# A change to a kernel

A Trainium2 kernel in Tile. Each change is traced through the code before it is run; then its result is given, and at the end why.

## The inputs

From the reference program:

~~~python
D_MODEL = 1024
BATCH = 1
SEQ = 256
DEPTH = 1
GRID_W = 64
CTX_LEN = 256
MLA_HEADS = 8
MLA_Q_RANK = 256
MLA_KV_RANK = 256
MLA_NOPE = 64
MLA_ROPE = 32
MLA_V = 64
MLA_SCALE = (MLA_NOPE + MLA_ROPE) ** -0.5
Q_BLOCK = 128
RET_HEADS = 4
RET_DK = 128
RET_DV = 128
RET_CHUNK = 128
D_FF = 2816
CONV_WIDTH = 3
ROPE_BASE = 10000.0
EPS = 1e-6
MLA_WIDTH = MLA_HEADS * MLA_V
RET_WIDTH = RET_HEADS * RET_DV
MIX_WIDTH = MLA_WIDTH + RET_WIDTH
IN_SIZES = (MLA_Q_RANK, MLA_KV_RANK, MLA_ROPE, RET_HEADS * RET_DK, RET_HEADS * RET_DK, RET_WIDTH, RET_WIDTH)
IN_SPLITS = tuple(int(v) for v in np.cumsum(IN_SIZES)[:-1])
IN_COLS = int(sum(IN_SIZES))
DEPTH_2 = 2
N_A_LAYERS = DEPTH_2 // 2
N_B_LAYERS = DEPTH_2 - N_A_LAYERS
CHUNK = 128
GMLP_WIDTH = 2 * D_MODEL
GMLP_GROUPS = 16
GMLP_GROUP_DIM = GMLP_WIDTH // GMLP_GROUPS
N_HEADS = 16
HEAD_DIM = D_MODEL // N_HEADS
FFN_HIDDEN = -(-8 * D_MODEL // (3 * 256)) * 256
_drawn_inputs = setup_inputs
def setup_inputs(seed=0):
    out = dict(first_inputs(seed))
    for name, value in second_inputs(seed + 1).items():
        if name != "x":
            out[name + "_2"] = value
    return out
def setup_inputs(seed=0):
    import zlib
    import numpy as np
    out = dict(_drawn_inputs(seed))
    spreads = {}
    factors = {'g_norm1': 8.0,
     'g_q': 8.0,
     'w_uq': 2.672,
     'g_kv': 8.0,
     'g_ret': 8.0,
     'g_norm2': 8.0,
     'conv_b': 8.0,
     'g_final': 2.728,
     'ada_b_2': 2.688,
     'pre_mix_g_2': 3.007,
     'post_ffn_g_2': 2.966,
     'a_b_in_2': 64.0,
     'a_ln_g_2': 56.347,
     'a_ln_b_2': 64.0,
     'kv_ada_b_2': 8.0,
     'kv_norm_g_2': 4.241,
     'k_norm_g_2': 8.0,
     'b_q_norm_g_2': 7.738,
     'post_mix_g_2': 5.688,
     'a_b_s_2': 7.993}
    for name, (base, spread) in spreads.items():
        noise = np.random.default_rng([zlib.crc32(name.encode()), seed]).standard_normal(out[name].shape)
        drawn = base * np.exp(spread * noise) if base else spread * noise
        out[name] = __import__('jax').numpy.asarray(drawn.astype(out[name].dtype))
    for name, factor in factors.items():
        out[name] = (out[name] * factor).astype(out[name].dtype)
    return out
~~~

## The kernel

This version passes the check below. Parts that the changes do not touch are left out, as marked.

~~~python
from collections import deque
from contextlib import ExitStack
import numpy as np
import concourse.bass as bass
import concourse.tile as tile
from concourse import mybir
F32 = mybir.dt.float32
F32R = mybir.dt.float32r
BF16 = mybir.dt.bfloat16
AF = mybir.ActivationFunctionType
ALU = mybir.AluOpType
AX = mybir.AxisListType
P = 128
D = 1024
KD = 8
T = 256
EPS = 1e-6
DFF = 2816
KF = 22
MLA_SCALE = 96.0 ** -0.5
NEG = -1.0e30
U4 = 1056
WMAX = 1040
R_RAW = 5
R_W = 7
L_W = 5
TAIL = 4
HEAD = 3
SPLIT_W = 4
SPLIT_J = 4
CUT = 2
V_SHARE = 0.93
V_LAG = 0.5
V_BACK = 3000
V_FORE = 6000
V_STEP = 600
A_LAG = 2
N_U4 = 18
N_U2 = 6
N_A = 3
ORDER = (
    "gt1", "B_f1", "A_f1", "B_m0", "A_m0", "B_f02", "gt2", "A_f02", "g_m0", "B_kv", "A_kv", "B_m1", "A_m1", "g_f0",
    "B_f12", "A_f12", "g_m1", "g_f1",
)
PACE = dict(
    rq=3, b=7, rk=12, rv=14, rg=15, uq=15, ukv=16, wo=29, fa0=30, fg0=35, fa1=38, fg1=41, fa2=43, fg2=45, dn=64, v0=64,
    v1=65, u0=67, u1=71, ao=80, sg00=86, su00=92, sg01=98, su01=105, sg02=109, su02=113, dn0=126, vf=127, k=131, q=135,
    g=139, fo=140, sg10=141, su10=142, sg11=143, su11=144, sg12=144, su12=144, dn1=144,
)
_COLS = [
    ("c", 1024), ("c_ctx", 1024), ("c_2", 1024), ("g_norm1", 1024), ("b_ada", 6144),
    ("g_norm2", 1024), ("pre_mix_g_2", 2048), ("pre_ffn_g_2", 2048), ("ada_b_2", 12288),
    ("kv_norm_g_2", 1024), ("kv_ada_b_2", 2048), ("g_q", 256), ("g_kv", 256),
    ("conv_w", 3 * 2 * DFF), ("conv_b", 2 * DFF), ("a_b_in_2", 4096), ("a_ln_g_2", 2048),
    ("a_ln_b_2", 2048),
]
_COFF = {}
_n = 0
for _name, _len in _COLS:
    _COFF[_name] = _n
    _n += _len // P
NPACK = _n
def _consts():
    p = np.arange(P)
    ident = np.eye(P, dtype=np.float32)
    m01 = (p[:, None] <= p[None, :]).astype(np.float32)
    nm = np.where(p[None, :] <= p[:, None], 0.0, NEG).astype(np.float32)
    ca = np.concatenate([ident, m01, nm], axis=1)
    t = np.arange(T)
    def angles(pos, dim):
        inv = np.float32(10000.0) ** (-np.arange(0, dim, 2, dtype=np.float32) / np.float32(dim))
        return pos.astype(np.float32)[:, None] * inv.astype(np.float32)[None, :]
    def tables(ang):
        c, s = np.cos(ang.astype(np.float64)), np.sin(ang.astype(np.float64))
        return (np.concatenate([c, c], -1).astype(np.float32), np.concatenate([-s, s], -1).astype(np.float32))
    cr, sr = tables(angles(t // 64, 16))
    cc, sc = tables(angles(t % 64, 16))
    cos_ax = np.concatenate([cr, cc], -1)
    sin_ax = np.concatenate([sr, sc], -1)
    cos_rt, sin_rt = tables(angles(t, 128))
    def tt(a):
        return a.reshape(2, P, -1).transpose(1, 0, 2).reshape(P, -1)
    expo = np.stack([t + 1.0, 256.0 - t, 255.0 - t, t * 1.0], -1).astype(np.float32)
    cb = np.concatenate([tt(cos_ax), tt(sin_ax), tt(cos_rt), tt(sin_rt), tt(expo)], axis=1)
    diff = (t[None, :] - t[:, None]).astype(np.float32)
    e1 = tt(np.maximum(diff, 0.0))
    e2 = tt(np.maximum(-diff, 0.0))
    cc_ = np.concatenate([e1, e2], axis=1)
    return ca, np.ascontiguousarray(cb), np.ascontiguousarray(cc_)
class Ledger:
    def __init__(self, engine, load):
        self.engine, self.load = engine, load
    def __getattr__(self, name):
        f = getattr(self.engine, name)
        def op(out, *args, **kw):
            src = args[0] if name in ("reduce_sum", "reduce_max", "bn_stats") else out
            n = 1
            for d in src.shape[1:]:
                n *= d
            self.load["vector"] += 60 + 1.05 * n * (0.6 if name in ("tensor_scalar", "tensor_copy") else 1)
            return f(out, *args, **kw)
        return op
class Core:
    def __init__(self, nc, load):
        self.nc, self.vector = nc, Ledger(nc.vector, load)
    def __getattr__(self, name):
        return getattr(self.nc, name)
class FT:
    def __init__(self, b, nk, name):
        n = (nk + 3) // 4
        self.b, self.nk, self.name = b, nk, name
        self.hu = Units(b, name + "h", n)
        self.lu = Units(b, name + "l", n)
    def hi(self, k):
        return self.hu[k // 4][:, k % 4]
    def lo(self, k):
        return self.lu[k // 4][:, k % 4]
class Units:
    def __init__(self, b, name, n):
        self.b, self.name, self.u = b, name, [None] * n
    def __getitem__(self, j):
        if self.u[j] is None:
            self.u[j] = self.b.u4([P, 4, T], F32R, f"{self.name}{j}")
        return self.u[j]
class Modulate:
    def __init__(self, b, ps, q, tt, A, B, ft):
        self.b, self.ps, self.q, self.A, self.B, self.ft = b, ps, q, A, B, ft
        self.sl = slice(tt * P, (tt + 1) * P)
        self.h = b.u2([P, 4, P], F32, "h32")
    def values(self, js, eng):
        nc = self.b.nc
        for j in js:
            k = 4 * self.q + j
            src, A, B = self.ps[:, j * P : (j + 1) * P], self.A[:, k : k + 1], self.B[:, k : k + 1]
            if eng is nc.scalar:
                nc.scalar.activation(self.h[:, j], src, AF.Identity, bias=B, scale=A)
            else:
                nc.vector.tensor_scalar(self.h[:, j], src, A, B, op0=ALU.mult, op1=ALU.add)
    def his(self, j0, j1):
        self.b.nc.scalar.copy(self.ft.hu[self.q][:, j0:j1, self.sl], self.h[:, j0:j1])
    def los(self, j0, j1):
        hi = self.ft.hu[self.q].bitcast(F32)[:, j0:j1, self.sl]
        self.b.nc.vector.tensor_tensor(self.ft.lu[self.q][:, j0:j1, self.sl], self.h[:, j0:j1], hi, op=ALU.subtract)
    def parts(self, j0, j1):
        self.his(j0, j1)
        self.los(j0, j1)
class Gated:
    gate = None
    direct = True
    def __init__(self, b, tt, ps):
        self.b, self.nc, self.ps = b, b.nc, ps
        self.x = b.x[:, tt]
        self.g = b.need(self.gate)
        self.ss = b.st(2, "ss")
# ... lines 155 to 161 left out
    def scale(self):
# ... lines 163 to 176 left out
class Normed(Gated):
    direct = False
    def early(self, b):
        if b == 0:
            self.ys = self.b.st(2, "yss")
        self.b.sumsq(self.ys[:, b : b + 1], self.ps[b], 1.0 / 32.0)
        super().early(b)
    def scale(self):
# ... lines 185 to 188 left out
class Final(Gated):
    def early(self, b):
        super().early(b)
        if b == 0:
            self.t2 = self.b.u4([P, D], F32, "xg")
            self.s2 = self.b.st(2, "ss2")
# ... lines 195 to 199 left out
    def scale(self):
# ... lines 201 to 205 left out
    def norm(self):
        nc, b = self.nc, self.b
        e, q = b.st(1, "fe"), b.st(1, "fq")
# ... lines 209 to 216 left out
class Builder:
    def __init__(self, tc, ins, out, ctx):
# ... lines 219 to 224 left out
        self.cp = pool("const", 1)
# ... lines 226 to 244 left out
        self.after = None
# ... lines 246 to 251 left out
    def st(self, n, name):
        self.uid += 1
        return self.ps_.tile([P, n], F32, tag="st", name=f"{name}_{self.uid}")
# ... lines 255 to 257 left out
    def const(self, shape, dt, name):
        return self.cp.tile(shape, dt, tag=name, name=name)
# ... lines 260 to 266 left out
    def tr(self, out, in_, n=P):
        self.load["tensor"] += 107
        self.nc.tensor.transpose(out, in_, self.ident[:n, :n])
    def rsqrt(self, ss, n, name):
        nc = self.nc
        e = self.st(n, name + "e")
        nc.gpsimd.tensor_scalar(e, ss, EPS, None, op0=ALU.add)
        r = self.st(n, name + "r")
        nc.gpsimd.tensor_tensor(r, e, self.mhalf[:, :n], op=ALU.pow)
        return r
    def sumsq(self, acc, src, scale):
        n = src.free_size() if callable(src.free_size) else src.free_size
        self.nc.scalar.activation(self.junk[:, :n], src, AF.Square, scale=scale, accum_out=acc)
# ... lines 280 to 353 left out
        after, self.after = self.after, None
# ... lines 355 to 396 left out
    def gemm_b(self, ft, nk, nm, name, pre=None, spread=None):
        ps = [self.bank(f"{name}{j}") for j in range((nm + 1) // 2)]
        k = 0
        while k < nk:
# ... lines 401 to 404 left out
            for j, (wh, wl) in enumerate(ws):
                kk = k + j
                for m in range(nm):
# ... lines 408 to 427 left out
        def add(name, w, c0, s, kind, b=None, gain=None, brow=None):
# ... lines 429 to 491 left out
        nc = self.nc
        gi, k, raw, _ = self.araws.popleft()
        name, w, c0, s, kind, b, gain, brow = self.groups[gi]
        sv = self.sil[:, k, s : s + 1]
        if k == 0:
            waiting = [j for j in self.jobs if j[1] is not None]
            if len(waiting) == 2:
                self.jobs.remove(waiting[0])
                waiting[0][2]()
            self.acc = self.pacc.tile([P, D], F32, tag="acc", name=f"acc_{name}")
            nc.vector.tensor_scalar(self.acc, raw, sv, None, op0=ALU.mult)
        else:
            nc.vector.scalar_tensor_tensor(self.acc, raw, sv, self.acc, op0=ALU.mult, op1=ALU.add)
        if k == 7:
            acc = self.acc
            if kind == "gate":
                self.gates[name], row = self.gates[name]
                nc.vector.tensor_tensor(acc[0:1, :], acc[0:1, :], row, op=ALU.add)
            self.jobs.append([7, name, lambda: self.finish_ada(gi, acc)])
        self.n_calc = 8 * gi + k + 1
    def run_jobs(self, free=True, force=None):
        for j in list(self.jobs):
            j[0] -= 1
            if (j[0] <= 0 and (free or j[1] is None)) or force is not None and force == j[1]:
                self.jobs.remove(j)
                j[2]()
    def fill(self, n):
        for j in [j for j in self.jobs if j[1] is not None][:n]:
            self.jobs.remove(j)
            j[2]()
    def finish_ada(self, gi, acc):
        nc = self.nc
        name, w, c0, s, kind, b, gain, brow = self.groups[gi]
        if kind == "gate":
            gt = self.gates[name]
            for h in range(2):
                ps = self.bank("gps")
                self.mm(ps, self.ones, acc[:, h * 512 : (h + 1) * 512], True, True)
                o = gt[:, h * 512 : (h + 1) * 512]
                if gain is None:
                    nc.scalar.copy(o, ps)
                else:
                    nc.vector.tensor_tensor(o, ps, o, op=ALU.mult)
            return
        col = self.st(8, "col")
        for q in range(2):
            ps = self.x_transpose(acc, q)
            for m in range(4):
                nc.scalar.activation(self.junk[:, :P], ps[:, m * P : (m + 1) * P], AF.Copy,
                                     accum_out=col[:, 4 * q + m : 4 * q + m + 1])
        v = self.const([P, 8], F32, f"v_{name}")
        nc.vector.tensor_tensor(v, col, self.pk[:, b : b + 8], op=ALU.add)
        if kind == "sc":
            nc.vector.scalar_tensor_tensor(v, v, 1.0, self.pk[:, gain : gain + 8], op0=ALU.add, op1=ALU.mult)
        self.vec[name] = v
    def need(self, name):
        gi = [g[0] for g in self.groups].index(name)
        while self.n_calc < 8 * (gi + 1):
            if not self.araws:
                self.pump_load()
            self.pump_calc()
        self.run_jobs(force=name)
        return self.vec.get(name) if name in self.vec else self.gates[name]
    def x_transpose(self, xs, q):
        ps = self.bank("xt")
        for j in range(4):
            k = 4 * q + j
            self.tr(ps[:, j * P : (j + 1) * P], xs[:, k * P : (k + 1) * P])
        return ps
    def split(self, ft, k, n, src):
        self.split_hi(ft, k, n, src)
        self.split_lo(ft, k, n, src)
    def split_hi(self, ft, k, n, src):
        u, o = k // 4, k % 4
        self.nc.scalar.copy(ft.hu[u][:, o : o + n], src)
    def split_lo(self, ft, k, n, src):
        u, o = k // 4, k % 4
        self.nc.vector.tensor_tensor(ft.lu[u][:, o : o + n], src, ft.hu[u].bitcast(F32)[:, o : o + n], op=ALU.subtract)
    def start(self):
        nc, i = self.nc, self.i
        self.pk = pk = self.const([P, NPACK], F32, "pk")
        nc.sync.dma_start(pk[:, 0:24], i["pack"][:, 0:24])
        self.x = self.const([P, 2, D], F32, "x")
        ca = self.const([P, 384], F32, "ca")
        self.ident, self.m01, self.nm = ca[:, 0:P], ca[:, P : 2 * P], ca[:, 2 * P : 3 * P]
        self.ones = self.const([P, P], F32, "ones")
        nc.gpsimd.memset(self.ones, 1.0)
        self.mhalf = self.const([P, 32], F32, "mhalf")
        nc.gpsimd.memset(self.mhalf, -0.5)
        self.junk = self.const([P, D], BF16, "junk")
        self.sil = self.const([P, 8, 3], F32, "sil")
        nc.scalar.activation(self.sil, pk[:, 0:24].rearrange("p (s k) -> p k s", s=3), AF.Silu)
        ps = [self.bank(f"ada{b}") for b in range(3)]
        acc = [self.u4([P, 768], F32, "acc0") for _ in range(2)]
        rows = self.u4([2, D], F32, "arow0"), self.u4([2, 512], F32, "arow1")
        un = [[None, None], [None, None]]
        xs = {}
        def stats(a, src):
            ss = self.st(1, "ss")
            self.sumsq(ss, src, 1.0 / 32.0)
            r = self.rsqrt(ss, 1, "rs")
            xs[a] = self.u4([P, D], F32, "xs")
            nc.scalar.activation(xs[a], src, AF.Copy, scale=r)
        def trans(a):
            for q in range(2):
                if a % 2 == 0:
                    un[a // 2][q] = self.u4([P, 4, T], F32, "xsT")
                p_ = self.x_transpose(xs[a], q)
                t0 = (a % 2) * P
                nc.scalar.copy(un[a // 2][q][:, :, t0 : t0 + P], p_.rearrange("p (k t) -> p k t", k=4))
        for k in range(8):
            raw = [self.raw() for _ in range(2)]
            for z in range(2):
                nc.sync.dma_start(raw[z][:, :D], i["w_ada"][k * P : (k + 1) * P, z * D : (z + 1) * D])
            if k == 1:
                for t in range(2):
                    nc.sync.dma_start(self.x[:, t], i["x"][t * P : (t + 1) * P, :])
                nc.sync.dma_start(ca, i["ca"])
                nc.sync.dma_start(pk[:, 24:], i["pack"][:, 24:])
            for s in range(2):
                if k == 0:
                    nc.vector.tensor_scalar(acc[s], raw[1][:, 256:1024], self.sil[:, k, s : s + 1], None, op0=ALU.mult)
                else:
                    nc.vector.scalar_tensor_tensor(acc[s], raw[1][:, 256:1024], self.sil[:, k, s : s + 1], acc[s],
                                                   op0=ALU.mult, op1=ALU.add)
            for b in range(3):
                n = 256 if b == 2 else 512
                self.mm(ps[b][0:2, :n], self.sil[:, k, 0:2], raw[b // 2][:, (b % 2) * 512 : (b % 2) * 512 + n], k == 0, k == 7)
                if k == 7:
                    o = rows[b // 2][:, (b % 2) * 512 : (b % 2) * 512 + n]
                    (nc.vector.tensor_copy if b == 1 else nc.scalar.copy)(o, ps[b][0:2, :n])
            if k in (2, 3):
                stats(k - 2, self.x[:, k - 2])
            if k in (3, 4):
                trans(k - 3)
        pt = self.bank("adaT")
        for s in range(2):
            for m in range(6):
                c = 2 * (10 + m) + s
                self.mm(pt[:, c : c + 1], acc[s][:, m * P : (m + 1) * P], self.ones[:, 0:1], True, True)
        for m in range(10):
            self.tr(pt[:, 2 * m : 2 * m + 2], rows[m // 8][:, (m % 8) * P : (m % 8 + 1) * P], 2)
        self.ahead(1)
        v = self.const([P, 2, 2, 8], F32, "v_start")
        b0, g0 = _COFF["b_ada"], _COFF["g_norm1"]
        nc.vector.tensor_tensor(
            v, pt[:, :32].rearrange("p (v k s) -> p s v k", v=2, s=2),
            pk[:, b0 : b0 + 16].rearrange("p (v k) -> p v k", v=2).unsqueeze(1).to_broadcast([P, 2, 2, 8]),
            op=ALU.add)
        nc.vector.scalar_tensor_tensor(
            v[:, :, 1], v[:, :, 1], 1.0, pk[:, g0 : g0 + 8].unsqueeze(1).to_broadcast([P, 2, 8]),
            op0=ALU.add, op1=ALU.mult)
        fts = [FT(self, 8, "hx"), FT(self, 8, "hc")]
        def pair(s, k):
            u_ = un[s][k // 4]
            for j in range(k % 4, k % 4 + 2):
                kk = k - k % 4 + j
                nc.vector.tensor_scalar(u_[:, j], u_[:, j], v[:, s, 1, kk : kk + 1], v[:, s, 0, kk : kk + 1],
                                        op0=ALU.mult, op1=ALU.add)
            self.split(fts[s], k, 2, u_[:, k % 4 : k % 4 + 2])
        def context():
            ctx = [self.u4([P, D], F32, f"ctx{t}") for t in range(2)]
            for t in range(2):
                nc.sync.dma_start(ctx[t], i["ctx"][t * P : (t + 1) * P, :])
            return [lambda t=t: stats(2 + t, ctx[t]) for t in range(2)] + [lambda t=t: trans(2 + t) for t in range(2)]
        return fts, pair, context
    def rope(self, dst, src, cos, sin, nh, w, name):
        nc = self.nc
# ... lines 660 to 663 left out
        c_b = cos.unsqueeze(1).to_broadcast([P, nh, n]) if nh > 1 else cos.unsqueeze(1)
# ... lines 665 to 669 left out
        for z in range(2):
            s_ = sn[:, :, z].unsqueeze(1)
            if nh > 1:
                s_ = s_.to_broadcast([P, nh, g, w])
            nc.vector.tensor_tensor(b5[:, :, :, z], s5[:, :, :, 1 - z], s_, op=ALU.mult)
        nc.vector.tensor_tensor(dst, a, t2.rearrange("p (h n) -> p h n", h=nh), op=ALU.add)
    def mixer1(self, hx, hc, pair, context):
# ... lines 677 to 680 left out
        heads = lambda p_: p_.rearrange("p (h n) -> p h n", h=4)
        flat = lambda p_: p_.rearrange("p h n -> p (h n)")
# ... lines 683 to 695 left out
        cax = self.const([P, 144], F32, "cax")
# ... lines 697 to 703 left out
        lg = self.const([P, 8], F32, "lg")
# ... lines 705 to 718 left out
        ss = self.st(6, "lss")
# ... lines 720 to 722 left out
        kpe = self.const([P, 4, 32], F32, "kpe")
# ... lines 724 to 730 left out
        def low_scale():
            rl = box["rl"]
            for a in range(4):
                pe = lok[a // 2][:, a % 2, 256:288].unsqueeze(1)
# ... lines 735 to 774 left out
        dec = self.const([P, 2, 4, 4], F32, "dec")
        self.lns = self.const([P, 1], F32, "lns")
# ... lines 777 to 789 left out
        def decays():
            nc.gpsimd.memset(self.lns, float(np.log(P ** -0.5)))
            nc.scalar.activation(lg, lg, AF.Exp)
# ... lines 793 to 796 left out
            nc.scalar.activation(dec, dec, AF.Exp)
# ... lines 798 to 801 left out
        def decay_masks(z):
# ... lines 803 to 806 left out
            nc.scalar.activation(dm[z], dm[z], AF.Exp, bias=self.lns)
# ... lines 808 to 852 left out
        def gn_1(t):
            mv = self.st(8, "rmv")
            for h in range(4):
                b6 = self.st(6, "rbn")
# ... lines 857 to 908 left out
        for a in range(4):
            nc.gpsimd.tensor_copy(k96[a][:, :, 64:96], kpe[:, a : a + 1].to_broadcast([P, 8, 32]))
# ... lines 911 to 939 left out
        def stage_s(u):
            h, t = divmod(u, 2)
            SB[u] = s_ = self.bank("sc")
            self.mm(s_, kq[h][:, 512 + t * P : 512 + (t + 1) * P], kq[h][:, :512], True, True)
        def stage_m(u):
            mx = MX[u] = self.st(1, "mx")
            nc.vector.reduce_max(mx, SB[u], axis=AX.X)
            nc.vector.tensor_scalar(mx, mx, -MLA_SCALE, None, op0=ALU.mult)
        def stage_e(u):
            p_ = SP[u] = self.u2([P, 512], F32, "P")
            sm = SM[u] = self.st(1, "sm")
            nc.scalar.activation(p_, SB.pop(u), AF.Exp, bias=MX.pop(u), scale=MLA_SCALE, accum_out=sm)
        def stage_n(u):
            p_, sm = SP[u], SM.pop(u)
            nc.vector.reciprocal(sm, sm)
            nc.vector.tensor_scalar(p_, p_, sm, None, op0=ALU.mult)
        def stage_p(u):
# ... lines 957 to 960 left out
            p_ = SP.pop(u)
            for a in range(4):
                self.tr(pp[:, a * P : (a + 1) * P], p_[:, a * P : (a + 1) * P])
# ... lines 964 to 1008 left out
    def rsqrt2(self, ss, name):
        nc = self.nc
        e = self.st(1, name + "e")
        nc.gpsimd.tensor_scalar(e, ss[:, 0:1], EPS, None, op0=ALU.add)
        nc.gpsimd.tensor_tensor(e, e, ss[:, 1:2], op=ALU.add)
        r = self.st(1, name + "r")
        nc.gpsimd.tensor_tensor(r, e, self.mhalf[:, 0:1], op=ALU.pow)
        return r
    def residual(self, ft, nk, name, upd, mods, pre=None, spread=None, split=False):
# ... lines 1018 to 1028 left out
        if mods is None:
            for tt in range(2):
                u[tt].early(0)
                u[tt].early(1)
                u[tt].scale()
# ... lines 1034 to 1041 left out
        u[0].scale()
# ... lines 1043 to 1050 left out
        nc.scalar.activation(xs[0][:, 512:], src[:, 512:], AF.Copy, scale=r)
        u[1].early(1)
        u[1].scale()
# ... lines 1054 to 1068 left out
        else:
# ... lines 1070 to 1088 left out
            nc.scalar.activation(xs[1][:, 512:], src[:, 512:], AF.Copy, scale=r)
# ... lines 1090 to 1158 left out
    def conv_ffn(self, h):
# ... lines 1160 to 1163 left out
        def conv_mid(dst, ps, f):
            for m in range(2):
                c = cw + nt + f + m
                nc.scalar.activation(dst[:, m], ps[:, m * T : (m + 1) * T], AF.Identity,
                                     bias=pk[:, cbias + f + m : cbias + f + m + 1], scale=pk[:, c : c + 1])
# ... lines 1169 to 1174 left out
        for c0, w in self.ffn_widths():
            nm = w // P
            f0 = c0 // P
            av = [self.u4([P, 4, T], F32, "fav") for _ in range((nm + 3) // 4)]
# ... lines 1179 to 1185 left out
            else:
                pa = self.gemm_b(h, 8, nm, "fa", spread=7)
                self.skew(nm // 2, lambda j, pair=pair, pa=pa, f0=f0: conv_mid(pair(j), pa[j], f0 + 2 * j),
                          lambda j, pair=pair, pa=pa, f0=f0: conv_sides(pair(j), pa[j], f0 + 2 * j))
            pg = self.gemm_b(h, 8, nm, "fg", spread=7)
# ... lines 1191 to 1204 left out
            self.skew(nm // 2, f1, f2, f3, f4, f5, f6)
        return hid
    def swiglu(self, h):
        nc = self.nc
        hid = FT(self, KF, "hid")
        for c0, w in self.ffn_widths():
            nm = w // P
            f0 = c0 // P
            gv = [self.u4([P, 4, T], F32, "sgv") for _ in range((nm + 3) // 4)]
# ... lines 1214 to 1218 left out
            else:
                pg = self.gemm_b(h, 8, nm, "sg", spread=7)
                for j in range(nm // 2):
                    self.bg.append(lambda j=j, f=fg, pg=pg: f(j, pg[j]))
            pu = self.gemm_b(h, 8, nm, "su", spread=7)
# ... lines 1224 to 1230 left out
            self.skew(nm // 2, fu, fh, fl)
        return hid
    def gmlp_prep(self):
# ... lines 1234 to 1241 left out
        def mask(j, q):
            sl = slice(4 * q, 4 * q + 4)
            nc.gpsimd.tensor_tensor(ws[j][:, sl], ws[j][:, sl], self.m01.unsqueeze(1).to_broadcast([P, 4, P]), op=ALU.mult)
# ... lines 1245 to 1256 left out
    def gmlp(self, h):
# ... lines 1258 to 1266 left out
        bn = [self.st(24, f"vbn{t}") for t in range(2)]
# ... lines 1268 to 1287 left out
        def ln_1(t):
            mv = self.st(2, "vmv")
            nc.vector.bn_aggr(mv, bn[t].rearrange("p (q s) -> p q s", s=6))
            mvr[t] = mv, self.rsqrt(mv[:, 1:2], 1, "vrs")
        def ln_2(t):
            mv, r = mvr[t]
            for j in range(2):
                nc.vector.tensor_scalar(v[t][j], v[t][j], mv[:, 0:1], r, op0=ALU.subtract, op1=ALU.mult)
        lg, bo = _COFF["a_ln_g_2"], _COFF["a_b_in_2"]
        gd = [self.u4([P, 4, T], F32, "gd") for _ in range(4)]
        def gate(g):
            dst = gd[g // 4][:, g % 4 : g % 4 + 2]
            ps = self.bank("sg")
            for z in range(2):
                for t in range(2):
                    self.mm(ps[:, z * T + t * P : z * T + (t + 1) * P],
                            v[t][(g + z) // 8][:, ((g + z) % 8) * P : ((g + z) % 8 + 1) * P],
                            self.wsT[(g + z) // 8][:, (g + z) % 8], True, True)
            for z in range(2):
                nc.vector.scalar_tensor_tensor(
                    dst[:, z].rearrange("p (n t) -> p n t", n=2),
                    ps[:, z * T : (z + 1) * T].rearrange("p (n t) -> p n t", n=2),
                    pk[:, lg + g + z : lg + g + z + 1],
                    self.t2[(g + z) // 8][:, (g + z) % 8].unsqueeze(1).to_broadcast([P, 2, P]),
                    op0=ALU.mult, op1=ALU.add)
        y = FT(self, 16, "y")
        def u_evac(j, ps):
            us = {}
            def pair(m):
                g = 8 * j + 2 * m
                return g, gd[g // 4][:, g % 4 : g % 4 + 2]
            def u1(m):
                g, _ = pair(m)
                us[m] = self.u2([P, 2, T], F32, "u")
                for z in range(2):
                    nc.scalar.activation(us[m][:, z], ps[m][:, z * T : (z + 1) * T], AF.Gelu_apprx_tanh,
                                         bias=pk[:, bo + g + z : bo + g + z + 1])
            def u2(m):
                g, a = pair(m)
                nc.vector.tensor_tensor(a, a, us.pop(m), op=ALU.mult)
            def u3(m):
                g, a = pair(m)
                self.split_hi(y, g, 2, a)
            def u4(m):
                g, a = pair(m)
                self.split_lo(y, g, 2, a)
            self.skew(4, u1, u2, u3, u4)
        for f in (ln_1, ln_2):
            for t in range(2):
                bg(lambda f=f, t=t: f(t))
        for g in range(0, 16, 2):
            bg(lambda g=g: self.defer(3, lambda: gate(g)))
        ps = self.gemm_b(h, 8, 8, "u0")
        u_evac(0, ps)
        ps = self.gemm_b(h, 8, 8, "u1")
        u_evac(1, ps)
        return y
    def fox(self, hkv, hq):
        nc, i = self.nc, self.i
        gk = self.const([P, 2, 64], F32, "gkq")
        nc.sync.dma_start(gk[:, 0], i["k_norm_g_2"].partition_broadcast(P).rearrange("q o n -> q (o n)"))
        nc.sync.dma_start(gk[:, 1], i["b_q_norm_g_2"].partition_broadcast(P).rearrange("q o n -> q (o n)"))
        fb = self.const([P, 16], F32, "fb")
        nc.sync.dma_start(fb, i["kv_b_f_2"].partition_broadcast(P).rearrange("q o n -> q (o n)"))
        bg = self.bg.append
        hr = {}
        def hn_1(ps, key):
            ss = self.st(16, "hss")
            for b in range(2):
                sq = self.u2([P, 8, 64], F32, "hsq")
                nc.scalar.activation(sq.rearrange("p h n -> p (h n)"), ps[b], AF.Square, scale=0.125)
                nc.vector.reduce_sum(ss[:, 8 * b : 8 * b + 8], sq, axis=AX.X)
            hr[key] = self.rsqrt(ss, 16, "hrs")
        def hn_2(ps, key, dst, gain):
            r = hr[key]
            for b in range(2):
                o = dst[:, 8 * b : 8 * b + 8, :64]
                nc.vector.tensor_tensor(o, ps[b].rearrange("p (h n) -> p h n", h=8),
                                        r[:, 8 * b : 8 * b + 8].unsqueeze(2).to_broadcast([P, 8, 64]), op=ALU.mult)
                if gain:
                    nc.vector.tensor_tensor(o, o, gk[:, 0].unsqueeze(1).to_broadcast([P, 8, 64]), op=ALU.mult)
        both = lambda f: [(f, 0, (0, 1)), (f, 1, (0, 1))]
        three = lambda f: [(f, 0, (0, 1, 2)), (f, 1, (0, 1, 2))]
        psv = self.gemm_a(three(hkv), 8, [(0, 384), (384, 384), (768, 272)], "vf", head=HEAD, tail=3, spread=6)
        vv = [self.u4([P, 16, 64], F32, f"vv{t}") for t in range(2)]
        ka = [self.u4([P, 16, 66], F32, f"ka{t}") for t in range(2)]
        qa = [self.u4([P, 16, 66], F32, f"qa{t}") for t in range(2)]
        lf = self.st(32, "lf")
        for t in range(2):
            vf = vv[t].rearrange("p h n -> p (h n)")
            nc.scalar.copy(vf[:, 0:384], psv[t][0][:, :384])
            nc.scalar.copy(vf[:, 384:768], psv[t][1][:, :384])
            nc.vector.tensor_tensor(lf[:, 16 * t : 16 * t + 16], psv[t][2][:, 256:272], fb, op=ALU.add)
            nc.vector.tensor_copy(vf[:, 768:1024], psv[t][2][:, :256])
        def logsig():
            z, w, d, r = (self.st(32, n) for n in ("lz", "lw", "ld", "lr"))
            nc.vector.tensor_scalar(z, lf, -1.0, None, op0=ALU.mult)
            nc.vector.tensor_tensor(z, z, lf, op=ALU.min)
            nc.scalar.activation(z, z, AF.Exp)
            nc.vector.tensor_scalar(w, z, 1.0, None, op0=ALU.add)
            nc.vector.tensor_scalar(d, w, -1.0, None, op0=ALU.add)
            nc.vector.tensor_tensor(d, z, d, op=ALU.subtract)
            nc.vector.reciprocal(r, w)
            nc.vector.tensor_tensor(d, d, r, op=ALU.mult)
            nc.scalar.activation(w, w, AF.Ln)
            nc.vector.tensor_tensor(w, w, d, op=ALU.add)
            nc.vector.tensor_scalar(lf, lf, 0.0, None, op0=ALU.min)
            nc.vector.tensor_tensor(lf, lf, w, op=ALU.subtract)
        def cumsum():
            pd = self.bank("dc")
            self.mm(pd[:, 0:16], self.m01, lf[:, 0:16], True, True)
            self.mm(pd[:, 16:32], self.m01, lf[:, 16:32], True, False)
            self.mm(pd[:, 16:32], self.ones, lf[:, 0:16], False, True)
            for t in range(2):
                dt_ = pd[:, 16 * t : 16 * t + 16].unsqueeze(2)
                nc.vector.tensor_copy(qa[t][:, :, 64:65], dt_)
                nc.vector.tensor_scalar(ka[t][:, :, 65:66], dt_, -1.0, None, op0=ALU.mult)
                nc.gpsimd.memset(qa[t][:, :, 65:66], 1.0)
                nc.gpsimd.memset(ka[t][:, :, 64:65], 1.0)
        def gains():
            nc.vector.tensor_scalar(gk[:, 0], gk[:, 0], 0.125, None, op0=ALU.mult)
            nc.vector.tensor_tensor(gk[:, 0], gk[:, 0], gk[:, 1], op=ALU.mult)
        bg(lambda: (logsig(), gains(), self.defer(5, cumsum)))
        psk = self.gemm_a(both(hkv), 8, [(0, 512), (512, 512)], "k")
        for t in range(2):
            bg(lambda t=t: hn_1(psk[t], ("k", t)))
        for t in range(2):
            bg(lambda t=t: hn_2(psk[t], ("k", t), ka[t], True))
        psq = self.gemm_a(both(hq), 8, [(0, 512), (512, 512)], "q")
        for t in range(2):
            bg(lambda t=t: hn_1(psq[t], ("q", t)))
        for t in range(2):
            bg(lambda t=t: hn_2(psq[t], ("q", t), qa[t], False))
        gf = [self.u4([P, 4, T], F32, f"gf{j}") for j in range(2)]
        oF = FT(self, 8, "of")
        kq, SP, SM, PT, pv, SB, MX, PB = ({} for _ in range(8))
        def stage_t(h):
            b = self.bank("fT")
            for t in range(2):
                self.tr(b[:66, t * P : (t + 1) * P], ka[t][:, h])
                self.tr(b[:66, T + t * P : T + (t + 1) * P], qa[t][:, h])
            t_ = self.u2([66, 512], F32, "fkq")
            (nc.vector.tensor_copy if h % 4 == 0 else nc.scalar.copy)(t_, b[:66, :])
            kq[h] = t_
        def stage_s(h):
            t_ = kq.pop(h)
            s_ = SB[h] = self.bank("fs")
            self.mm(s_[:, 0:P], t_[:, T : T + P], t_[:, 0:P], True, True)
            self.mm(s_[:, P : 3 * P], t_[:, T + P : 2 * T], t_[:, 0:T], True, True)
        def stage_m(h):
            s_ = SB[h]
# ... lines 1439 to 1447 stand in the diff
            sm = SM[h] = self.st(2, "fsm")
            nc.scalar.activation(p_[:, 0:P], s_[:, 0:P], AF.Exp, bias=mx[:, 0:1], accum_out=sm[:, 0:1])
            nc.scalar.activation(p_[:, P : 3 * P], s_[:, P : 3 * P], AF.Exp, bias=mx[:, 1:2], accum_out=sm[:, 1:2])
        def stage_n(h):
            p_, sm = SP[h], SM.pop(h)
            nc.vector.reciprocal(sm, sm)
            nc.vector.tensor_scalar(p_[:, 0:P], p_[:, 0:P], sm[:, 0:1], None, op0=ALU.mult)
            nc.vector.tensor_scalar(p_[:, P : 3 * P], p_[:, P : 3 * P], sm[:, 1:2], None, op0=ALU.mult)
        def stage_p(h):
            p_ = SP.pop(h)
            b = PB[h] = self.bank("fPT")
            for j in range(3):
                self.tr(b[:, j * P : (j + 1) * P], p_[:, j * P : (j + 1) * P])
        def stage_q(h):
            t_ = PT[h] = self.u4([P, 384], F32, "fPTs")
            nc.scalar.copy(t_, PB.pop(h)[:, :384])
        def stage_v(h):
            if h % 4 == 0:
                pv[h // 4] = self.bank("fpv")
            b = pv[h // 4]
            pr = (h % 4) // 2
            rows = slice((h % 2) * 64, (h % 2) * 64 + 64)
            t_ = PT.pop(h)
            self.mm(b[rows, pr * T : (pr + 1) * T], vv[0][:, h], t_[:, 0:T], True, False)
            self.mm(b[rows, pr * T + P : (pr + 1) * T], vv[1][:, h], t_[:, T:384], False, True)
        def stage_w(q):
            g = gf[q // 2][:, 2 * (q % 2) : 2 * (q % 2) + 2]
            nc.vector.tensor_tensor(g, g, pv[q].rearrange("p (m t) -> p m t", m=2), op=ALU.mult)
            self.split(oF, 2 * q, 2, g)
        psg = self.gemm_b(hq, 8, 8, "g")
        self.flush_bg()
        stage_t(0)
        for j in range(4):
            nc.scalar.activation(gf[j // 2][:, 2 * (j % 2) : 2 * (j % 2) + 2], psg[j].rearrange("p (m t) -> p m t", m=2), AF.Sigmoid)
        for h in range(1, 4):
            stage_t(h)
        for h in range(3):
            stage_s(h)
            stage_m(h)
            stage_e(h)
        stage_t(4)
        stage_n(0)
        stage_n(1)
        for h in range(16):
            stage_p(h)
            if h + 3 < 16:
                stage_s(h + 3)
            if h >= 5 and h % 4 == 1:
                stage_w(h // 4 - 1)
            if h + 3 < 16:
                stage_m(h + 3)
            stage_q(h)
            if h + 3 < 16:
                stage_e(h + 3)
            if h + 2 < 16:
                stage_n(h + 2)
            if h >= 1:
                stage_v(h - 1)
            if h + 5 < 16:
                stage_t(h + 5)
        stage_v(15)
        stage_w(3)
        return oF
    def build(self):
        nc, i = self.nc, self.i
        w = i["w_in"]
        plan = self.plan
        for name, c0, wd in (("rq", 544, 512), ("b", 0, 544), ("rk", 1056, 512), ("rv", 1568, 512), ("rg", 2080, 512)):
            plan(name, w, 0, 8, c0, wd)
        plan("uq", i["w_uq"], 0, 2, 0, 768)
        plan("ukv", i["w_ukv"], 0, 2, 0, 1024)
        plan("wo", i["w_out"], 0, 8, 0, 1024)
        for j, (c0, wd) in enumerate(self.ffn_widths()):
            plan(f"fa{j}", i["w_up"], 0, 8, c0, wd)
            plan(f"fg{j}", i["w_up"], 0, 8, DFF + c0, wd)
        plan("dn", i["w_down"], 0, 22, 0, 1024)
        for name, c0 in (("v0", 2048), ("v1", 3072), ("u0", 0), ("u1", 1024)):
            plan(name, i["a_w_in_2"], 0, 8, c0, 1024)
        plan("ao", i["a_w_out_2"], 0, 16, 0, 1024)
        def plan_ffn(l):
            gu = i["ffn_w_gu_2"][l]
            for j, (c0, wd) in enumerate(self.ffn_widths()):
                plan(f"sg{l}{j}", gu, 0, 8, c0, wd)
                plan(f"su{l}{j}", gu, 0, 8, DFF + c0, wd)
            plan(f"dn{l}", i["ffn_w_down_2"][l], 0, 22, 0, 1024)
        plan_ffn(0)
# ... lines 1534 to 1573 left out
def _arrays(inputs):
    f = lambda n: np.ascontiguousarray(inputs[n])
# ... lines 1576 to 1579 left out
    for name, n in (("c", 0), ("c_ctx", 0), ("c_2", 0)) + tuple(_COLS[3:]):
        cols.append(np.asarray(inputs[name]).reshape(-1, P).T)
    out["pack"] = np.ascontiguousarray(np.concatenate(cols, axis=1))
# ... lines 1583 to 1593 left out
    out["a_wsT_2"] = np.ascontiguousarray(np.asarray(inputs["a_w_s_2"])[0].transpose(2, 0, 1)).reshape(P, 2048)
# ... lines 1595 to 1597 left out
    out["ca"], out["cb"], out["cc"] = _consts()
    return {n: np.ascontiguousarray(a) for n, a in out.items()}
# ... lines 1600 to 1614 left out
~~~

## The check

Each version is built for the chip and then run in the instruction-level simulator with its race detector on. The run must end, and the outputs must be finite and agree with the reference within bounds. A version can fail by a data race, a semaphore race, a deadlock, NaN or inf, wrong values, a read of memory that it has not written, or a refusal by the build. The simulator fills memory that was never written with NaN and refuses most reads of bytes that still belong to an earlier tile. Tile gives a tile its slot at its first write; tiles of one tag take their slots in the order in which the code first writes them, while other ready work may be reordered; a deadlock over slots is found when the kernel is built.

## Change 1, to the kernel above

~~~diff
--- before.py
+++ after.py
@@ -1439,9 +1439,8 @@
             dg = s_.rearrange("p (a n) -> p a n", a=2)[:, :, :P]
             nc.vector.tensor_tensor(dg, dg, self.nm.unsqueeze(1).to_broadcast([P, 2, P]), op=ALU.add)
             mx = MX[h] = self.st(2, "fmx")
-            nc.vector.reduce_max(mx[:, 0:1], s_[:, 0:P], axis=AX.X)
-            nc.vector.reduce_max(mx[:, 1:2], s_[:, P : 3 * P], axis=AX.X)
-            nc.vector.tensor_scalar(mx, mx, -1.0, None, op0=ALU.mult)
+            nc.vector.tensor_tensor_reduce(s_[:, 0:P], s_[:, 0:P], self.nm, 1.0, NEG, ALU.add, ALU.max, mx[:, 0:1])
+            nc.vector.reduce_max(mx[:, 1:2], s_[:, P : 3 * P], axis=AX.X, negate=True)
         def stage_e(h):
             s_, mx = SB.pop(h), MX.pop(h)
             p_ = SP[h] = self.u4([P, 384], F32, "fP")
~~~

### Trace

1. The single hunk is in `stage_m(h)` of `fox`.
 - Removed: `reduce_max` of `s_[:, 0:P]` into `mx[:, 0:1]`.
 - Removed: `reduce_max` of `s_[:, P : 3 * P]` into `mx[:, 1:2]`.
 - Removed: the `tensor_scalar` that multiplied both columns of `mx` by -1.0.
 - Added: `tensor_tensor_reduce` with out and in0 `s_[:, 0:P]`, in1 `self.nm`, constants 1.0 and NEG, ops add and max, accumulator `mx[:, 0:1]`.
 - Added: `reduce_max` of columns 128..383 into `mx[:, 1:2]` with `negate=True`.
 - Touched: one `fs` PSUM bank, the two-column `fmx` tile under tag `st`, and the constant `nm`. No pool tag, tile count or shape changes.

2. Layout of the bank. `stage_s` writes `s_[:, 0:P]` (query tile 0 against keys 0..127) and `s_[:, P : 3 * P]` (query tile 1 against keys 0..255). Columns 384..511 are not written. `dg` views the bank as 2 x 256 and takes the first 128 of each, so columns 0..127 and 256..383, the two diagonal blocks. The new instructions read 0..127 and 128..383, all of them written. No unwritten byte is read.

3. Does the retained `dg` addition make the mask apply twice? It does for block 0: `dg` adds nm and the fused instruction adds nm again. Kept entries get 0 + 0. Masked ones reach about -2e30, well within the fp32 range of 3.4e38. Their exponential is 0 either way, so the double mask is harmless. The initial value NEG lies below every kept score, and each row keeps at least its own diagonal entry.

4. Operand legality. in0 is in PSUM and `nm` is a slice of the SBUF tile `ca`, so only one tensor input is PSUM, which is what the Trainium skill's PSUM page permits for VectorE. The output is fp32 in PSUM, a 4-byte write. All operands start at partition 0 with 128 rows. In-place use has out and in0 at identical addresses, element for element. `Ledger` takes `out` and computes its load from `out.shape`, passing the remaining positional arguments through. The builder's own signatures for the fused call and for `negate` are not printed; the argument order reads naturally as scale, initial scalar, two ops, accumulator.

5. Ordering. `dg` add, fused add, second reduction and then `stage_e` on ScalarE all touch tracked tiles. Tile inserts the waits for same-engine and cross-engine dependences. The accumulator destination `mx[:, 0:1]` is a named operand, so the ScalarE read as bias is a tracked dependence too. Slot count: `MX[h]` is still a single `st` tile per head, first written one instruction sooner in place of the removed reduction. No race or slot cycle emerges.

6. What sign does each column of `mx` carry now? `stage_e` uses `bias=mx[:, 0:1]` for block 0 and `bias=mx[:, 1:2]` for columns 128..383. Before, both were -max. Column 1 is still -max by `negate=True`. Column 0 is the max of (s + nm): positive sense, and no line negates it before `stage_e`. Block 0 therefore computes exp(s + max).

7. Does normalisation hide that? `stage_n` multiplies by the reciprocal of the row sum, so a constant shift cancels mathematically: exp(s+max)/sum equals the right softmax while everything stays in range. The matter turns on score size. `hn_2` normalises k and q to unit rms over 64 entries; `gains` sets the combined gain to 0.125 * k gain * q gain. The inputs scale these by 8.0 and 7.738, a product of 61.9. With base gains near 1, q.k of unit-rms vectors has spread about 8, times 0.125 gives 1, times 61.9 gives about 62.

8. By hand for h = 0, row 0: only key 0 is kept, with score x of spread 62. The forget terms cancel on the diagonal. exp(2x) exceeds fp32 range for x > 44.4 and vanishes for x below about -52. Row 100 has 101 candidates, so max is about 150 and exp(300) is inf. Then the sum is inf, `reciprocal` gives 0, and inf * 0 in `stage_n` is NaN. A vanished row gives sum 0, reciprocal inf and 0 * inf = NaN too. The same holds for a middle head 7 and for head 15. The base gain draw is left out; only gains far below 1 would keep s + max under 88.

9. Block 1 for every head keeps bias -max and remains correct.

10. Weighing: memory, order and operands close. The lost negation in column 0 is certain on every schedule, and its effect with the amplified gains is overflow in `stage_e`, first as inf in `p_` and `sm`, then NaN through `stage_p` and `stage_v`. Forecast: non-finite values; the residual doubt is the unseen base gains, and the unseen builder signature.

Verdict before the run: it produces NaN or inf (chance of passing: 6 in 100).

### Result

The version produced NaN or inf.

~~~text
NonfiniteError: dt.float32@fs_997_9066_set:[[512, 128], [1, 128]]_acted has 5510 nonfinite elements, 33.63037109375%
~~~

## Trying a fix

Steps 6 and 8 found it. The message's `fs` tile and `[[512, 128], [1, 128]]` fit the first exponential of `stage_e`, over `s_[:, 0:P]`; 5510 of its 16384 results are the printed 33.63 percent. Column 0 of `mx` needs its negation back.

~~~diff
--- before.py
+++ after.py
@@ -1441,4 +1441,5 @@
             mx = MX[h] = self.st(2, "fmx")
             nc.vector.tensor_tensor_reduce(s_[:, 0:P], s_[:, 0:P], self.nm, 1.0, NEG, ALU.add, ALU.max, mx[:, 0:1])
+            nc.vector.tensor_scalar(mx[:, 0:1], mx[:, 0:1], -1.0, None, op0=ALU.mult)
             nc.vector.reduce_max(mx[:, 1:2], s_[:, P : 3 * P], axis=AX.X, negate=True)
         def stage_e(h):
~~~

With `mx[:, 0:1]` at minus the row maximum, the largest exponent in block 0 is 0 and the row sum is at least 1. The second mask only lowers entries that already give 0. No tile is added, and the in-place write is tracked. The first exponential failed before the second could be checked, so the remaining doubt is whether `negate=True` negates the finished maximum rather than the input. Chance of passing: 90 in 100.

The patched version passed the check.

The run confirms that negating `mx[:, 0:1]` cures the fault, and settles the doubt on `negate=True`: negating the input would have made the masked entries of columns 256..383 a huge positive bias. The patched version was not run on a chip. It gives up folding column 0's negation away, and block 0 is still masked twice. `stage_m` of `mixer1` keeps its negation and needs no mending.

## Why change 1 failed

The code decides this case: each block that an activation reads needs a per-row bias that keeps the exponents in the range of fp32 and the row sum above 0. Minus the row maximum, times the activation's scale where there is one, always does so as long as that scale is positive; plus the maximum does not once scores are large. Before the change, `nc.vector.tensor_scalar(mx, mx, -1.0, None, op0=ALU.mult)` negated both columns, and so protected both exponentials of `stage_e`.

A chip would be harmed (not run): the Trainium skill's ScalarE page gives func(scale * in + bias) in fp32, and such exponents overflow fp32.

The trace in hindsight. The forecast was right. Step 6 decided it. One side remark is false: step 5 says `MX[h]` is "first written one instruction sooner". Both versions first write it in the instruction directly after the `dg` addition, so its place is unchanged. Step 8's sizes rest on base gains not printed; the result settles that they are large enough. Step 4's doubt about the builder's signatures is settled: the patched version passes with the same fused call and with `negate=True`. The NaN through `reciprocal` in step 8, and its spread through `stage_p` and `stage_v` in step 10, were not reached, since the run stopped at the activation over `fs`. The recounted 8.0 * 7.738 = 61.9 and 88.7 / 2 = 44.4 hold.

To carry over. When a max, negate and exponential sequence is fused, write down the sign of each bias column and of the stored scores at the activation that reads them, for each block separately.
